# Start-up of the first two projection units, the row statistics and operand turning ahead of the MLP, and the order of operand splits around the first MLP products

A Trainium2 kernel in Tile, reviewed for correctness before it was run.

## The reference

~~~python
import math
import jax, jax.numpy as jnp
from jax import lax
import numpy as np
D_MODEL = 1024
BATCH = 1
SEQ = 2048
DEPTH = 1
HEAD_DIM = 64
CONV_WIDTH = D_MODEL // 2
CONV_GROUPS = CONV_WIDTH // HEAD_DIM
CONV_K = 3
LRU_WIDTH = D_MODEL
LRU_HEADS = LRU_WIDTH // HEAD_DIM
LRU_CONV_K = 4
LRU_C = 8.0
MIX_WIDTH = CONV_WIDTH + LRU_WIDTH
IN_COLS = 3 * CONV_WIDTH + 2 * LRU_WIDTH
D_FF = 4 * D_MODEL
EPS = 1e-6
kernel_name = "hymba_style_shortconv_rglru_block"
def rmsnorm(x, g):
    xf = x.astype(jnp.float32)
    y = xf * lax.rsqrt(jnp.mean(xf * xf, axis=-1, keepdims=True) + EPS)
    return (y * g.astype(jnp.float32)).astype(x.dtype)
def causal_dwconv(x, w):
    k_len = w.shape[0]
    s = x.shape[1]
    xp = jnp.pad(x, ((0, 0), (k_len - 1, 0), (0, 0)))
    y = w[0] * xp[:, 0:s]
    for k in range(1, k_len):
        y = y + w[k] * xp[:, k:k + s]
    return y
def block_diag_linear(x, w, b):
    bt, s, _ = x.shape
    xh = x.reshape(bt, s, LRU_HEADS, HEAD_DIM)
    y = jnp.einsum('bshi,hij->bshj', xh, w).reshape(bt, s, LRU_WIDTH)
    return y + b
def rg_lru(x, w_a, b_a, w_x, b_x, lam):
    r = jax.nn.sigmoid(block_diag_linear(x, w_a, b_a).astype(jnp.float32))
    i = jax.nn.sigmoid(block_diag_linear(x, w_x, b_x).astype(jnp.float32))
    log_a = -LRU_C * r * jax.nn.softplus(-lam.astype(jnp.float32))
    a = jnp.exp(log_a)
    mult = jnp.sqrt(-jnp.expm1(2.0 * log_a))
    bx = mult * (i * x.astype(jnp.float32))
    def combine(lhs, rhs):
        a1, b1 = lhs
        a2, b2 = rhs
        return a1 * a2, a2 * b1 + b2
    _, h = lax.associative_scan(combine, (a, bx), axis=1)
    return h.astype(x.dtype)
def setup_inputs(seed: int = 0) -> dict:
    key = jax.random.key(seed)
    ks = jax.random.split(key, 20)
    L = DEPTH
    nrm = jax.random.normal
    x = nrm(ks[0], (BATCH, SEQ, D_MODEL), jnp.float32)
    norm_mix_g = 1.0 + 0.02 * nrm(ks[1], (L, D_MODEL), jnp.float32)
    w_in = nrm(ks[2], (L, D_MODEL, IN_COLS), jnp.float32) * D_MODEL ** -0.5
    conv_w = nrm(ks[3], (L, CONV_K, CONV_WIDTH), jnp.float32) * CONV_K ** -0.5
    rnn_conv_w = nrm(ks[4], (L, LRU_CONV_K, LRU_WIDTH), jnp.float32) * LRU_CONV_K ** -0.5
    rnn_conv_b = 0.01 * nrm(ks[5], (L, LRU_WIDTH), jnp.float32)
    w_a = nrm(ks[6], (L, LRU_HEADS, HEAD_DIM, HEAD_DIM), jnp.float32) * HEAD_DIM ** -0.5
    b_a = 0.01 * nrm(ks[7], (L, LRU_WIDTH), jnp.float32)
    w_x = nrm(ks[8], (L, LRU_HEADS, HEAD_DIM, HEAD_DIM), jnp.float32) * HEAD_DIM ** -0.5
    b_x = 0.01 * nrm(ks[9], (L, LRU_WIDTH), jnp.float32)
    a_c = jax.random.uniform(ks[10], (L, LRU_WIDTH), jnp.float32, 0.9, 0.999)
    s = a_c ** (1.0 / LRU_C)
    lru_lambda = jnp.log(s) - jnp.log1p(-s)
    g_norm_conv = 1.0 + 0.02 * nrm(ks[11], (L, CONV_WIDTH), jnp.float32)
    g_norm_rnn = 1.0 + 0.02 * nrm(ks[12], (L, LRU_WIDTH), jnp.float32)
    w_out = nrm(ks[13], (L, MIX_WIDTH, D_MODEL), jnp.float32) * MIX_WIDTH ** -0.5
    norm_mlp_g = 1.0 + 0.02 * nrm(ks[14], (L, D_MODEL), jnp.float32)
    w_mlp_in = nrm(ks[15], (L, D_MODEL, D_FF), jnp.float32) * D_MODEL ** -0.5
    w_mlp_out = nrm(ks[16], (L, D_FF, D_MODEL), jnp.float32) * D_FF ** -0.5
    final_norm_g = 1.0 + 0.02 * nrm(ks[17], (D_MODEL,), jnp.float32)
    return {"x": x, "norm_mix_g": norm_mix_g, "w_in": w_in, "conv_w": conv_w,
            "rnn_conv_w": rnn_conv_w, "rnn_conv_b": rnn_conv_b,
            "w_a": w_a, "b_a": b_a, "w_x": w_x, "b_x": b_x,
            "lru_lambda": lru_lambda, "g_norm_conv": g_norm_conv,
            "g_norm_rnn": g_norm_rnn, "w_out": w_out, "norm_mlp_g": norm_mlp_g,
            "w_mlp_in": w_mlp_in, "w_mlp_out": w_mlp_out,
            "final_norm_g": final_norm_g}
def reference(x, norm_mix_g, w_in, conv_w, rnn_conv_w, rnn_conv_b, w_a, b_a,
              w_x, b_x, lru_lambda, g_norm_conv, g_norm_rnn, w_out,
              norm_mlp_g, w_mlp_in, w_mlp_out, final_norm_g):
    split_pts = [CONV_WIDTH, 2 * CONV_WIDTH, 3 * CONV_WIDTH,
                 3 * CONV_WIDTH + LRU_WIDTH]
    for l in range(DEPTH):
        h = rmsnorm(x, norm_mix_g[l])
        u = jnp.einsum('bsd,dc->bsc', h, w_in[l])
        gate_b, gate_c, v, x_r, g = jnp.split(u, split_pts, axis=-1)
        y_conv = gate_b * causal_dwconv(gate_c * v, conv_w[l])
        xr = causal_dwconv(x_r, rnn_conv_w[l]) + rnn_conv_b[l]
        y_rnn = rg_lru(xr, w_a[l], b_a[l], w_x[l], b_x[l], lru_lambda[l])
        y_rnn = y_rnn * jax.nn.gelu(g)
        y = jnp.concatenate([rmsnorm(y_conv, g_norm_conv[l]),
                             rmsnorm(y_rnn, g_norm_rnn[l])], axis=-1)
        x = x + jnp.einsum('bsc,cd->bsd', y, w_out[l])
        h = rmsnorm(x, norm_mlp_g[l])
        z = jnp.square(jax.nn.relu(jnp.einsum('bsd,df->bsf', h, w_mlp_in[l])))
        x = x + jnp.einsum('bsf,fd->bsd', z, w_mlp_out[l])
    return rmsnorm(x, final_norm_g)
_drawn_inputs = setup_inputs
def setup_inputs(seed=0):
    import zlib
    import numpy as np
    out = dict(_drawn_inputs(seed))
    spreads = {}
    factors = {'b_a': 28.086,
     'b_x': 21.869,
     'g_norm_conv': 82.129,
     'g_norm_rnn': 62.939,
     'norm_mlp_g': 13.776,
     'final_norm_g': 23.358}
    for name, (base, spread) in spreads.items():
        noise = np.random.default_rng([zlib.crc32(name.encode()), seed]).standard_normal(out[name].shape)
        drawn = base * np.exp(spread * noise) if base else spread * noise
        out[name] = __import__('jax').numpy.asarray(drawn.astype(out[name].dtype))
    for name, factor in factors.items():
        out[name] = (out[name] * factor).astype(out[name].dtype)
    return out
~~~

## The kernel before

This version passed the check below.

Parts that the change does not touch are left out, as marked.

~~~python
from contextlib import ExitStack, nullcontext
from itertools import chain
import concourse.bass as bass
import concourse.tile as tile
from concourse import mybir
from concourse._compat import with_exitstack
from concourse.masks import make_identity
F32 = mybir.dt.float32
F32R = mybir.dt.float32r
AF = mybir.ActivationFunctionType
ALU = mybir.AluOpType
MUL, ADD, SUB, MAX = ALU.mult, ALU.add, ALU.subtract, ALU.max
P = 128
SEQ = 2048
D = 1024
KD = D // P
TB = 512
NB = SEQ // TB
NT = TB // P
NLRU = 8
NCONV = 4
COL_B, COL_C, COL_V, COL_X, COL_G = 0, 512, 1024, 1536, 2560
DFF = 4096
NS = DFF // 512
EPS = 1e-6
TSLOTS = 27
WSLOTS = 15
WARM = 6
AHEAD = 2
LEAD1 = 2
SUMS1 = 4
LEAD2 = 2
IN_AHEAD = 3
SOONER = 200
PERIOD = 4
BG_FROM = 10
ORDER = (1, 2, 6, 5, 7, 3, 4)
GAP = 0.12
NEAR = 0.05
LOADED = 1.28
MOVED = 1.36
LANDED = 1.4
SWITCH = 6
SOON = 6
TAIL = 20
T_ROOM = 15
LEADS = (0, 0, 2, 3, 2, 1, 2, 2, 2, 2, 2, 3, 2, 2)
IN_W = ((1, 1), (2, 0), (2, 1), (3, 0), (3, 1))
D_SPLIT = 9
D_CONV = 18
D_SIG = 8
LEAVE_XR = 1
LEAVE_SUM = 2
NEED_W = 6
SUMS_FROM = 45.0
FACTORS = {}
for k in range(2):
    for n in range(4):
        FACTORS.setdefault(12 + 8 * n + 4 * k, []).append((True, 2 + k, n))
        FACTORS.setdefault(17 + 8 * n + 4 * k, []).append((False, 2 + k, n))
    for n in range(3):
        FACTORS.setdefault(46 + k + 2 * n, []).append((False, 2 + k, 4 + 2 * n))
PAIR_UNITS = "c0 g1 v0 x0 x1 x2 g0 x3 g2 b0 g3 c1 v1 b1".split()
PAIR_ITEMS = "c0.0 g1.0 bc1 hv00 hv0.0 G1.0 g1.1 G0.0 c0.1 x0.1 x1.1 v0.1 G0.1 x2.1 G1.1 x2.0 "
PAIR_ITEMS += "g0.1 x3.1 G2.0 x3.0 g2.1 g2.0 G2.1 b0.1 G3.0 b0.0 g3.1 G3.1 c1.0 g3.0 v1.0 b1.0 "
PAIR_ITEMS += "sB0 v1.1 qA0 c1.1 b1.1 sp0 W0 qA1 W1"
SUM_AT = ("x2 x2 b0 x3 g3", "x1 x1 x2 g2 c1", "x0 x1 x2 x3 g3")
def KEEP(u, n):
    return 3 <= u < n + 3
ROWS = [
# ... lines 71 to 96 left out
):
    nc = tc.nc
    V = nc.vector
# ... lines 100 to 105 left out
    cp = ctx.enter_context(tc.tile_pool(name="cp", bufs=1))
    cp.tile([P, 120], F32, name="pad")
    hp = ctx.enter_context(tc.tile_pool(name="hp", bufs=2))
    tp = ctx.enter_context(tc.tile_pool(name="tp", bufs=TSLOTS))
    wp = ctx.enter_context(tc.tile_pool(name="wp", bufs=WSLOTS))
    xp = ctx.enter_context(tc.tile_pool(name="xp", bufs=3))
    sp = ctx.enter_context(tc.tile_pool(name="sp", bufs=4))
    rp = ctx.enter_context(tc.tile_pool(name="rp", bufs=1))
    dp = ctx.enter_context(
        tc.tile_pool(name="dp", bufs=2, space=bass.MemoryType.DRAM)
    )
    psp = ctx.enter_context(
        tc.tile_pool(name="psp", bufs=4, space=bass.MemoryType.PSUM)
    )
    elsewhere = set()
    def temp(name, shape=(P, 2, TB), dt=F32):
        if name in elsewhere:
            return wp.tile(list(shape), dt, tag="w", name=name)
        return tp.tile(list(shape), dt, tag="t", name=name)
    def wtile(name, shape, dt=F32):
        return wp.tile(list(shape), dt, tag="w", name=name)
    def psum(name, shape=(P, 2, TB)):
        return psp.tile(list(shape), F32, tag="ps", name=name)
    def wide(name, extra):
        return xp.tile([P, 2, TB + extra], F32, tag="x", name=name)
    def small(name):
        return sp.tile([P, NT], F32, tag=name, name=name)
# ... lines 133 to 136 left out
    PAIRED = 2
    UNITS = ("x0", "g0", "x1")
    UNITS += tuple(PAIR_UNITS)
    SECOND = ("x1", "x3", "g1", "g3", "c1", "v1", "b1")
    COLS = dict(x=COL_X, g=COL_G, c=COL_C, v=COL_V, b=COL_B)
# ... lines 142 to 145 left out
    NU = len(UNITS) - 3
    cache = {}
    def put_by(u, tiles):
        cache[units[u][0]] = []
        for part in tiles:
            row = []
            for k, t in enumerate(part):
# ... lines 153 to 155 left out
                d = dp.tile(list(t.shape), F32, name="d_w")
# ... lines 157 to 161 left out
    cursor = [0]
    def load_tiles(srcs, shape, name, new):
        tiles = []
        for s in srcs:
# ... lines 166 to 168 left out
        return tiles
    def split_into(hi, lo, src, lo_engine=None):
        nc.scalar.copy(hi, src)
        return (lo_engine or V).tensor_tensor(lo, src, hi.bitcast(F32), SUB).ins
    def load_unit(u):
# ... lines 174 to 185 left out
        splits[u] = (his, los)
    def split_unit(u, lo_engine=None):
        if u >= len(units) or u in splits:
            return
# ... lines 190 to 200 left out
        splits[u] = (his, los)
    def take(nm, ahead=AHEAD, lo_engine=None):
        u = cursor[0]
        assert units[u][0] == nm, (units[u][0], nm)
# ... lines 205 to 218 left out
    def passes(s, m):
        return [(s[0], m[0]), (s[0], m[1]), (s[1], m[0])]
    def mm_cols(ps, w, h, j, ks=range(KD)):
        for k in ks:
            pl = passes(w, h)
            for i, (ws, hs) in enumerate(pl):
# ... lines 225 to 230 left out
                )
    def whole(h):
        return tuple((lambda k, t=t: t[:, k, :]) for t in h)
    made = {}
    ident = cp.tile([P, P], F32, name="ident")
# ... lines 236 to 238 left out
    warm = cp.tile([P, 1], F32, name="warm")
    nc.scalar.activation(warm, ones_raw[:, 0:1], AF.Sqrt)
    ones_r = cp.tile([P, P], F32R, name="ones_r")
# ... lines 242 to 257 left out
    def load_xt(b, qs=range(4)):
        for q in qs:
            r = temp("xT")
            nc.sync.dma_start(
                r,
                x_t[q * 256 : q * 256 + 256, b * TB : b * TB + TB].rearrange(
# ... lines 264 to 266 left out
            xtt[b, q] = r
    def x_half(b, t, dh):
        return xt[b, t // 2, dh][:, t % 2, :]
    def gain(src):
        g = temp("gain", (P, D))
        nc.sync.dma_start(g, src[None, :].broadcast_to([P, D]))
        return g
    def load_gates():
        r = temp("gate_raw", (P, NLRU, P))
        nc.sync.dma_start(r, gate_w.rearrange("p (c q) -> p c q", q=P))
        return r
    gates = []
    def split_gates(r):
        hi = temp("gate_hi", (P, NLRU, P), F32R)
        lo = temp("gate_lo", (P, NLRU, P), F32R)
        split_into(hi, lo, r)
        gates[:] = hi, lo, 0
    gates_kept = []
    def keep_gates():
        for t in gates[:2]:
            d = dp.tile([P, NLRU, P], F32, name="d_gate")
            nc.sync.dma_start(d, t.bitcast(F32))
            gates_kept.append(d)
    def half_gates(k):
        n = NLRU // 2
        t = temp("gate_half", (P, 2, n, P), F32R)
        for i, d in enumerate(gates_kept):
            nc.sync.dma_start(t[:, i].bitcast(F32), d[:, n * k : n * k + n, :])
        gates[:] = t[:, 0], t[:, 1], n * k
    def start_w(u, i):
        srcs, shape = units[u][1]
        raws.setdefault(u, []).extend(load_tiles(srcs[i : i + 1], shape, "raw", wtile))
    nrows = sum(n for _, n in ROWS)
    prm = cp.tile([P, nrows], F32, name="prm")
    nc.sync.dma_start(prm, rows_t)
    for q in range(4):
        if q % 2 == 0:
            raws.setdefault(0, []).append(wtile("raw", units[0][1][1]))
        ks = slice(2 * (q % 2), 2 * (q % 2) + 2)
        (nc.sync if q else nc.scalar).dma_start(
            raws[0][q // 2][:, ks, :], units[0][1][0][q // 2][:, ks, :]
        )
        r = temp("xT")
        for i in range(2):
            k0 = 256 * q + 128 * i
            nc.sync.dma_start(r[:, i, :], x_t[k0 : k0 + P, 0:TB])
        xtt[0, q] = r
    start_w(1, 0)
    start_w(1, 1)
    load_x(0)
    off = {}
    o = 0
    for nm, n in ROWS:
        off[nm] = o
        o += n
    gmix = prm[:, off["norm_mix_g"] : off["norm_mix_g"] + KD]
    def rstd_of(dst, v, n):
        a = small("rs_a")[:, :n]
        s = small("rs_s")[:, :n]
        q = small("rs_q")[:, :n]
        V.tensor_scalar(a, v, 1.0 / D, EPS, MUL, ADD)
        root = nc.scalar.activation(s, a, AF.Sqrt)
        V.reciprocal(s, s)
        if n == 1:
            V.scalar_tensor_tensor(q, s, a, s, MUL, MUL)
        else:
            V.tensor_mul(q, s, s)
            V.tensor_mul(q, q, a)
        V.tensor_scalar(q, q, -0.5, 1.5, MUL, ADD)
        V.tensor_mul(dst, s, q)
        return root.ins
    HALF = [slice(0, 512), slice(512, D)]
    def squares(b, ts):
        s2 = [small("s2_%d" % i)[:, : len(ts)] for i in range(2)]
        for i in range(2):
            for k, t in enumerate(ts):
                xv = x_half(b, t, i)
                nc.scalar.activation(xv, xv, AF.Square, accum_out=s2[i][:, k : k + 1])
        return s2
    def norm_rows(s2, n):
        rs = small("rs_x")[:, :n]
        V.tensor_add(s2[0], s2[0], s2[1])
        rstd_of(rs, s2[0], n)
        return rs
    def diagonal(rs, n):
        hi = temp("diag_hi", (P, n, P), F32R)
        lo = temp("diag_lo", (P, n, P), F32R)
        for k in range(n):
            f = rs[:, k : k + 1]
            V.tensor_scalar(hi[:, k, :], ident, f, None, MUL)
            V.scalar_tensor_tensor(lo[:, k, :], ident, f, hi[:, k, :].bitcast(F32), MUL, SUB)
        return hi, lo
    def diagonal_act(rs, n):
        hi = temp("diag_hi", (P, n, P), F32R)
        lo = temp("diag_lo", (P, n, P), F32R)
        for k in range(n):
            f = rs[:, k : k + 1]
            nc.scalar.activation(hi[:, k, :], ident, AF.Copy, scale=f)
            V.scalar_tensor_tensor(lo[:, k, :], ident, f, hi[:, k, :].bitcast(F32), MUL, SUB)
        return hi, lo
    def spread(diag, n, ps=None):
        if ps is None:
            ps = psum("bc", (P, n * P))
        for i, d in enumerate(diag):
            nc.tensor.matmul(
                ps, ones_r, d.rearrange("p n q -> p (n q)"), start=i == 0, stop=i == 1
            )
# ... lines 374 to 377 left out
    def new_h():
        return (
            hp.tile([P, KD, TB], F32R, tag="h", name="h_hi"),
            hp.tile([P, KD, TB], F32R, tag="h", name="h_lo"),
        )
    start_x = psum("start_x")
    row0 = temp("row0")
    with tc.manual_schedule(
        engines={nc.scalar.engine, nc.vector.engine, nc.tensor.engine}
    ):
        h = new_h()
        for _ in range(WARM):
            nc.tensor.matmul(start_x[:, 0, :P], ones_raw, ones_raw, start=True, stop=True)
        for _ in range(WARM):
            nc.tensor.matmul(start_x[:, 0, :P], ones_raw, ones_raw, start=True, stop=True)
        his = [wtile("w_hi", units[0][1][1], F32R) for _ in range(2)]
        los = [wtile("w_lo", units[0][1][1], F32R) for _ in range(2)]
        w = (his, los)
        for q in range(4):
            n, ks = q // 2, slice(2 * (q % 2), 2 * (q % 2) + 2)
            if q == 0:
                V.tensor_copy(his[n][:, ks], raws[0][n][:, ks])
            for k in (2 * q, 2 * q + 1):
                nc.scalar.activation(
                    h[0][:, k], xtt[0, q][:, k % 2], AF.Copy, scale=gmix[:, k : k + 1]
                )
                if q and k % 2 == 0:
                    nc.scalar.copy(his[n][:, ks], raws[0][n][:, ks])
                V.scalar_tensor_tensor(
                    h[1][:, k],
                    xtt[0, q][:, k % 2],
                    gmix[:, k : k + 1],
                    h[0][:, k].bitcast(F32),
                    MUL,
                    SUB,
                )
                if k % 2 == 0:
                    V.tensor_tensor(
                        los[n][:, ks], raws[0][n][:, ks], his[n][:, ks].bitcast(F32), SUB
                    )
        for q in range(4):
            for n, (a, c) in enumerate(((0, 0), (0, 1), (1, 0))):
                for k in (2 * q, 2 * q + 1):
                    for j in range(2):
                        nc.tensor.matmul(
                            start_x[:, j],
                            w[a][k // 4][:, k % 4, j * P : (j + 1) * P],
                            h[c][:, k],
                            start=k == 0 and n == 0,
                            stop=k == KD - 1 and n == 2,
                        )
        raws.pop(0)
        cursor[0] = 1
        split_unit(1)
        w = take("g0", ahead=0)
        load_unit(2)
        s2 = squares(0, range(NT))
        split_unit(2)
        diag = diagonal(norm_rows(s2, NT), NT)
        start_g = psum("start_g")
        hk = whole(h)
        mm_cols(start_g, w, hk, 0, ks=range(4))
        mm_cols(start_g, w, hk, 1, ks=range(4))
        mm_cols(start_g, w, hk, 0, ks=range(4, KD))
        mm_cols(start_g, w, hk, 1, ks=range(4, KD))
        w = take("x1", ahead=0)
        start_x1 = psum("start_x1")
        mm_cols(start_x1, w, hk, 0, ks=range(4))
        mm_cols(start_x1, w, hk, 1, ks=range(4))
        bc = spread(diag, NT)
        mm_cols(start_x1, w, hk, 0, ks=range(4, KD))
        mm_cols(start_x1, w, hk, 1, ks=range(4, KD))
        nc.scalar.copy(row0[:, 0], bc)
        nc.scalar.activation(row0[:, 1], bc, AF.Square)
    made.update(x0=start_x, g0=start_g, x1=start_x1)
    load_unit(3)
    load_unit(4)
    gate_raw = load_gates()
    split_unit(3)
    def par(nm, i):
        return prm[:, off[nm] + i : off[nm] + i + 1]
    lam = prm[:, off["lru_lambda"] : off["lru_lambda"] + 8]
    L8 = [P, NLRU]
    sp4 = cp.tile(L8, F32, name="sp4")
    sp8 = cp.tile(L8, F32, name="sp8")
    l_neg = cp.tile(L8, F32, name="l_neg")
    l_u = cp.tile(L8, F32, name="l_u")
    def softplus_begin():
        l_abs = cp.tile(L8, F32, name="l_abs")
        V.tensor_scalar(l_neg, lam, -1.0, 0.0, MUL, MAX)
        V.scalar_tensor_tensor(l_abs, l_neg, 2.0, lam, MUL, ADD)
        nc.scalar.activation(l_u, l_abs, AF.Exp, scale=-1.0)
    def softplus_end():
        l_d, l_w, l_w2, l_s = (cp.tile(L8, F32, name="l_" + n) for n in ("d", "w", "w2", "s"))
        stt = V.scalar_tensor_tensor
        V.tensor_scalar(l_d, l_u, 2.0, None, ADD)
        V.reciprocal(l_d, l_d)
        V.tensor_mul(l_w, l_u, l_d)
        V.tensor_mul(l_w2, l_w, l_w)
        V.tensor_scalar(l_s, l_w2, 2.0 / 15, None, MUL)
        for n in (13, 11, 9, 7, 5, 3):
            stt(l_s, l_s, 2.0 / n, l_w2, ADD, MUL)
        stt(l_s, l_s, 2.0, l_w, ADD, MUL)
        V.tensor_add(l_s, l_s, l_neg)
        V.tensor_scalar(sp4, l_s, -4.0, None, MUL)
        V.tensor_scalar(sp8, l_s, -8.0, None, MUL)
    made_at = {}
    halo = cp.tile([P, NLRU, 3], F32, name="halo")
    haloc = cp.tile([P, NCONV, 2], F32, name="haloc")
    state = cp.tile([P, NLRU, 1], F32, name="state")
# ... lines 488 to 509 left out
    def spill(nm, t):
        d = dp.tile(list(t.shape), F32, name="d_" + nm)
        made_at["sp"] = nc.sync.dma_start(d, t).ins
        return d
    def refill(nm, d):
        t = temp(nm, tuple(d.shape))
        made_at["sp"] = nc.sync.dma_start(t, d).ins
        return t
    def split_new(src, new, nm, lo_engine=None):
        shape = list(src.shape)
        hi = new(nm + "_hi", shape, F32R)
# ... lines 521 to 527 left out
    class Up:
        def __init__(self, s, by_act=False):
            self.s = s
            self.by_act = by_act
# ... lines 532 to 547 left out
        def sums(self, i):
# ... lines 549 to 555 left out
            if i == 3:
                tt(self.a12, self.a12, self.s2, SUB)
        def prepare(self, i):
            src = {1: "a11", 2: "a12", 6: "s2", 5: "a21", 7: "s3", 3: "a12", 4: "a22"}[i]
            self.ready[i] = split_new(getattr(self, src), wtile, "w")
# ... lines 561 to 586 left out
        def drain(self, i, Z):
            def snap(ps):
                t = temp("snap")
                made_at["snap"] = nc.scalar.copy(t, ps).ins
                return t
            def square(t):
                if self.s < 3 or self.by_act:
                    nc.scalar.activation(t, t, AF.Relu)
# ... lines 595 to 638 left out
    class Down:
# ... lines 640 to 666 left out
        def last_sum(self, a):
            V.tensor_tensor(self.b[a, 21], self.b[a, 21], self.t[6, a], SUB)
            self.t[4, a] = self.b[a, 21]
        def prepare(self, i, a):
            z = split_new(self.z.pop((i, a)), wtile, "z")
            self.ready[i, a] = (z, split_new(self.t[i, a] if (i, a) in self.t else self.b[a, {1: 11, 2: 21}[i]], wtile, "w"))
# ... lines 673 to 741 left out
    class Finish:
        def __init__(self, b, dh):
            self.b, self.dh = b, dh
            self.ss = [small("fs_%d" % i) for i in range(2)]
            self.rs = small("fs_r")
        def square(self, t, dh, junk):
            return nc.scalar.activation(
                junk,
# ... lines 750 to 753 left out
            )
        def first(self):
            self.g = gain(final_norm_g)
            self.junk = temp("sq")
# ... lines 758 to 772 left out
        def mean(self, tt, n):
            self.a, self.y, self.q = (small("rs_" + nm)[:, :n] for nm in "asq")
            put("V", V.scalar_tensor_tensor,
                self.a, self.ss[0][:, tt], -1.0, self.ss[1][:, tt], MUL, SUB)
        def root(self, tt, n):
            if n == 1:
                put("A", nc.scalar.activation,
# ... lines 780 to 791 left out
        def factors(self, t0, n):
# ... lines 793 to 795 left out
            self.newton(tt, n)
        def send(self, t, half, queue=None):
            r0 = self.b * TB + t * P
            (queue or nc.sync).dma_start(outf[r0 : r0 + P, HALF[half]], x_half(self.b, t, half))
        def row_first(self, t, queue=None):
            xv = x_half(self.b, t, self.dh)
            put("A", nc.scalar.activation, xv, xv, AF.Copy, scale=self.rs[:, t : t + 1])
# ... lines 803 to 874 left out
    bcs = [cp.tile([P, TB], F32, name="bcs%d" % i) for i in range(2)]
# ... lines 876 to 966 left out
    def pair_mixers(h, end, st):
# ... lines 968 to 975 left out
        T_ADD, T_HALF, T_TAP, T_FIRST, T_SCAN = 1.14, 0.61, 0.665, 0.44, 1.19
        T_CAST, T_ACT, T_OUT, T_UNIT = 0.955, 0.61, 0.93, 5.45
        SIG, TANH, EXP, SQRT, GELU = ("s",), ("s", "e", "g"), ("e",), ("q",), ("g",)
# ... lines 979 to 1009 left out
        def mark(after=(), **kw):
            return Op("D", 0.0, due=0, after=after, **kw)
        def tensor():
            used = set()
            for m, it in enumerate(items):
# ... lines 1015 to 1074 left out
        def weight(k):
# ... lines 1076 to 1095 left out
            flow.moved(2 + 2 * (u not in SECOND), flow.clock["V"])
        def rows_added(acc, n, q, due, give):
            if not acc:
                acc.extend((temp("acc"), [False] * 2))
# ... lines 1100 to 1320 left out
        def out_weights(g):
            W = [P, 2, TB]
# ... lines 1323 to 1336 left out
            def put(i, src):
# ... lines 1338 to 1343 left out
                for t in (hi.bitcast(F32), src):
                    d = dp.tile(W, F32, name="d_sum")
# ... lines 1346 to 1402 left out
        def quotient(n):
# ... lines 1404 to 1406 left out
            end["quotient"](n)
        def scaled():
            o = end["o"]
            need = begins("W", 1)
# ... lines 1411 to 1449 left out
    HALVES = {
# ... lines 1451 to 1453 left out
    PORDER = ("x0", "g0", "x1", "g1", "c", "v", "b")
    sums_of = {}
    in_mlp = []
    def prepare_sums():
        tt = V.tensor_tensor
        W = [P, 4, 256]
        def load(nm, f, k):
            t = xp.tile(W, F32, tag="x", name="w_in")
            unit = HALVES[nm][f]
            nc.sync.dma_start(t, src_col(w_in, COLS[unit[0]] + 256 * int(unit[1]))[0][k])
            return t
        def split(src):
            hi = temp("sum_hi", W, F32R)
            split_into(hi, src.bitcast(F32R), src)
            return hi
        def put(nm, i, hi, src):
            row = []
            for t in (hi.bitcast(F32), src):
                d = dp.tile(W, F32, name="d_sum")
# ... lines 1473 to 1500 left out
    OUT_ROWS = (("oB0", "oB1", "oA0"), ("oB2", "oB3", "oA1"))
# ... lines 1502 to 1518 left out
    LAST = (6, 7, 4, 5, 3)
    def mixers2(b, H, rest, st):
# ... lines 1521 to 1534 left out
        def at(n, fn, *args):
            todo.setdefault(min(n, len(seq) - 1), []).append((fn, *args))
        def square(y, q):
            return nc.scalar.activation(q, y, AF.Square).ins
        def add_rows(acc, n, q):
            if not acc:
                acc.append(temp("acc"))
# ... lines 1542 to 1549 left out
        def spill_y(y):
            d = dp.tile(list(y.shape), F32, name="d_y")
# ... lines 1552 to 1760 left out
        for fn, *args in todo.pop(len(seq)):
            fn(*args)
    def turn(xs, t, r, g=None):
        ps = psum("tps", (P, KD, P))
        for k in range(KD):
# ... lines 1766 to 1778 left out
    H = {}
# ... lines 1780 to 1783 left out
    def new_operand(i):
        return operand(i, [[temp("H%d" % i, dt=F32R) for _ in range(2)] for _ in range(2)])
    def split_pair(i, srcs):
        t = new_operand(i)
        for q in range(2):
            split_into(t[0][q], t[1][q], srcs[q])
    def first_operands():
        r = []
        for i in (1, 2):
            w = hp.tile([P, 2, 4, TB], F32R, tag="h", name="H%d" % i)
            operand(i, [[w[:, n, 2 * q : 2 * q + 2] for q in range(2)] for n in range(2)])
            r.append(w)
        return r
    def split_first(ws, n, src):
        i, q = n // 2, n % 2
        ks = slice(2 * q, 2 * q + 2)
        split_into(ws[i][:, 0, ks], ws[i][:, 1, ks], src)
    def other_sums(r0, r1, t2, q):
        V.tensor_tensor(r0[q], r1[q], r0[q], SUB)
        V.tensor_tensor(t2[q], r1[2 + q], r0[q], SUB)
    def later_operands(n, r0, r1, t2):
        if n == 4:
            for q in range(2):
# ... lines 1807 to 1821 left out
    def rows(name, n):
        return rp.tile([P, n], F32, tag=name, name=name)
    def stats_of(acc, n, ps):
        for t in range(NT):
            nc.tensor.matmul(
# ... lines 1827 to 1843 left out
    class WOut:
# ... lines 1845 to 1847 left out
        def load(self, i, g):
# ... lines 1849 to 1853 left out
            self.w[i, g] = row
        def split(self, i, g, src):
            hi, lo = temp("y_hi", dt=F32R), temp("y_lo", dt=F32R)
            split_into(hi, lo, src)
            self.y[i, g] = hi, lo
        def multiply(self, i, t, ps, gs, first, final):
            n = 0
            for g in gs:
# ... lines 1862 to 1890 left out
    gm = cp.tile([P, KD], F32, name="gm")
    def pair_before_mlp(b, ups, by_hand):
# ... lines 1893 to 1900 left out
        def load(n):
            for i, g in todo[:n]:
                o.load(i, g)
            del todo[:n]
        def rest(n):
            if n == 0:
                half_gates(0)
# ... lines 1908 to 1941 left out
        B = (0, 1)
        Y = [None, None]
# ... lines 1944 to 1947 left out
        def homes():
            for k in range(2):
                raws_y = hp.tile([P, 4, 2, TB], F32, tag="h", name="y_raw")
# ... lines 1951 to 1975 left out
        def fourth_sum(g):
            tt(y[0, 1, g], y[0, 1, g], y[0, 0, g], SUB)
        def scale(n, k, row):
            t = y[n, k, 2]
            for j in range(2):
# ... lines 1981 to 1983 left out
        X = []
# ... lines 1985 to 1988 left out
        def open_x():
            X.extend(psum("wo_x") for _ in range(2))
            load(2)
        def first_product(gs, first, final):
            for t in range(NT):
                o.multiply(1, t, X, gs, first, final)
# ... lines 1995 to 2039 left out
        for k in range(2):
            scale(1, k, row)
        for t in range(NT):
            o.add(1, t, X, rB)
        o.multiply(2, 1, Y, range(3), True, True)
        sums(2, temp)
        second_sum(2)
        for t in (2, 3):
            o.multiply(2, t, Y, range(3), True, True)
        hi, lo = temp("y_hi", dt=F32R), temp("y_lo", dt=F32R)
        nc.scalar.copy(hi, y[0, 0, 2])
        for t in range(2):
            o.add(2, t, Y, rB)
# ... lines 2053 to 2058 left out
        TORDER = (0, 2, 1, 3)
        def product(i, ps, first, behind):
            for n, t in enumerate(TORDER):
                o.multiply(i, t, ps, range(3), first, True)
                o.add(i, t, ps, rB)
                behind(n, t)
        def prepare(i, src, n):
            if n == 0:
                load(3)
            if n < 3:
                o.split(i, n, src[n])
        def of(n, k):
            return [y[n, k, g] for g in range(3)]
        def in_sixth(n, t):
            prepare(5, s1, n)
            if n < 3:
                fourth_sum(n)
        product(6, X, False, in_sixth)
        Y = [psum("wo_w") for _ in range(2)]
        xs = {}
        ss = {}
        if early:
            nc.gpsimd.dma_start(gm, mlp_g_t)
        def square(b, t, i, first):
            if first:
                ss[b, t] = small("ss")
            nc.scalar.activation(
                junk[i], x_half(b, t, i), AF.Square, accum_out=ss[b, t][:, i : i + 1]
            )
        def root(b, t):
            s = ss.pop((b, t))
            rs = small("rs")[:, 0:1]
            V.tensor_add(s[:, 0:1], s[:, 0:1], s[:, 1:2])
            rstd_of(rs, s[:, 0:1], 1)
            return rs
        def scaled(b, t, rs):
            xs[t] = temp("xs")
            V.tensor_scalar(xs[t][:, 1, :], x_half(b, t, 1), rs, None, MUL)
            nc.scalar.activation(xs[t][:, 0, :], x_half(b, t, 0), AF.Copy, scale=rs)
            keep_half(b, t)
        def in_fifth(n, t):
            prepare(3, of(0, 1), n)
            square(b, t, 0, True)
        raw0, cut = [], []
        def cut_squares(t):
            if not cut:
                cut.append(hp.tile([P, KD, 4, NT, 32], F32, tag="h", name="cut"))
            for dh in (1, 0):
                V.transpose(
                    cut[0][:, 4 * dh : 4 * dh + 4, :, t, :],
                    xs[t][:, dh, :].rearrange("p (k g i) -> p k g i", k=4, g=4),
                )
        def move_squares():
            raw0.extend(temp("raw0", (P, KD, P)) for _ in range(4))
            for a in range(4):
                for g in range(4):
                    nc.sync.dma_start(
                        raw0[a][32 * g : 32 * g + 32],
                        cut[0][32 * a : 32 * a + 32, :, g].rearrange("p k t i -> p k (t i)"),
                    )
        def in_third(n, t):
            prepare(7, of(1, 0), n)
            square(b, t, 1, False)
            scaled(b, t, root(b, t))
            cut_squares(t)
            if n == 3:
                load(3)
                move_squares()
        product(5, Y, True, in_fifth)
        product(3, Y, False, in_third)
        ups[0].load((0,))
        load_x_half(b + 1, 0)
        hw = []
        def gain_rows(a):
            tt(raw0[a], raw0[a], gm[:, :, None].broadcast_to([P, KD, P]), MUL)
        def first_hi(i, a):
            sl = slice(a * P, (a + 1) * P)
            nc.scalar.copy(hw[i][:, 0, :, sl], raw0[a][:, 4 * i : 4 * i + 4])
        def first_lo(i, a):
            sl = slice(a * P, (a + 1) * P)
            hi, lo = (hw[i][:, n, :, sl] for n in range(2))
            tt(lo, raw0[a][:, 4 * i : 4 * i + 4], hi.bitcast(F32), SUB)
        def in_seventh(n, t):
            prepare(4, of(1, 1), n)
            square(b + 1, t, 1, True)
            if n > 1:
                for a in (2 * n - 4, 2 * n - 3):
                    gain_rows(a)
            if n == 3:
                hw.extend(first_operands())
                for a in range(4):
                    first_hi(0, a)
                for a in range(4):
                    first_lo(0, a)
        product(7, X, False, in_seventh)
        ups[0].prepare(ORDER[0])
        for a in range(4):
            first_hi(1, a)
        first_lo(1, 0)
        first_lo(1, 1)
        ups[1].load((0,))
        r1 = []
        def in_fourth(n, t):
            square(b + 1, t, 0, False)
            if n == 0:
                first_lo(1, 2)
                first_lo(1, 3)
            if n == 1:
                ups[0].prepare(ORDER[1])
            if n == 2:
                r1.extend(temp("r1") for _ in range(4))
            if n > 1:
                turn(xs[TORDER[n - 2]], TORDER[n - 2], r1, gm)
            scaled(b + 1, t, root(b + 1, t))
        product(4, X, False, in_fourth)
        ups[1].prepare(ORDER[0])
        return xs, raw0, r1, gm, TORDER
    def turns(r0, r1=None, g=None, order=range(NT)):
        turned = 2 if r1 else 0
        r1 = r1 or [temp("r1") for _ in range(4)]
        t2 = [temp("T2") for _ in range(2)]
        h56 = []
        def rest(t, xs):
            if t not in order[:turned]:
                turn(xs, t, r1, g)
            if not h56:
                h56.extend((new_operand(6), new_operand(5)))
            sl = slice(t * P, (t + 1) * P)
            for q in range(2):
                t1 = r0[t][:, 2 * q : 2 * q + 2, :]
                V.tensor_tensor(t1, r1[q][:, :, sl], t1, SUB)
                V.tensor_tensor(t2[q][:, :, sl], r1[2 + q][:, :, sl], t1, SUB)
                split_into(h56[0][0][q][:, :, sl], h56[0][1][q][:, :, sl], t2[q][:, :, sl])
                split_into(h56[1][0][q][:, :, sl], h56[1][1][q][:, :, sl], t1)
        return r1, t2, rest
    def mlp(b, ups, r0, r1, t2, rest, xs, turns_at, prepared):
        Z = {}
        in_mlp.append(b)
        seq = [(s, i) for s in range(3) for i in ORDER[:2]]
        seq += [(s, i) for s in range(3) for i in ORDER[2:]]
        seq += [(s, i) for s in range(3, NS) for i in ORDER]
        downs = [Down(s) for s in range(NS // 2)]
        for n in range(-LEAD1, len(seq)):
            m = n + LEAD1
            if prepared <= m < len(seq):
                ups[seq[m][0]].prepare(seq[m][1])
            m = n + SUMS1
            if 0 <= m < len(seq):
                ups[seq[m][0]].sums(seq[m][1])
            if n == -LEAD1:
                if prepared < 3:
                    ups[1].load((0,))
                ups[0].load((1,))
            if n < 0:
                continue
            s, i = seq[n]
            ups[s].multiply(i, H)
            if s == NS - 1 and i in (3, 4):
                with tc.issue_after(made_at["snap"]):
                    downs[0].prepare(1, i - 3)
            ups[s].drain(i, Z)
            if n == 0:
                ups[2].load((0,))
            for t in turns_at.get(n, ()):
                rest(t, xs[t])
            if n == 4:
                ups[1].load((1,))
            later_operands(n, r0, r1, t2)
            if i == 5 and s >= 2 and s + 1 < NS:
                ups[s + 1].load()
            if b < PAIRED:
                for fn, k, at in FACTORS.get(n, ()):
                    (next_rows if fn else next_part)(k, at)
            if b < PAIRED and BG_FROM <= n < len(seq) - 6 and i != 3:
                step()
            if i == 3 and s == 0:
                ups[2].load((1,))
            if s == NS - 1:
                if i in (1, 2):
# ... lines 2238 to 2240 left out
                    downs[0].load(i - 1, hp.tile([P, 4, 2, 512], F32, tag="h", name="w2_first"))
# ... lines 2242 to 2252 left out
        more = b + 2 < NB
        seq = [(s, i, a) for s in range(NS // 2) for i in ORDER for a in range(2)]
        fetched = 5
        for n in range(-LEAD2, len(seq)):
            m = n + LEAD2
            if m < len(seq):
                s, i, a = seq[m]
                if m > 1:
                    downs[s].prepare(i, a)
                if s and a == 0 and i in (1, 2):
                    downs[s].sums(i - 1)
# ... lines 2264 to 2300 left out
            if end and (i, a) == (5, 0):
                ends = [Finish(b, 0), Finish(b + 1, 1)]
                ends[0].first()
            if end and (i, a) == (3, 1):
                if more:
                    for t in range(NT):
                        ends[0].add(t, None)
                else:
                    stated[0] = True
                    ends[0].halves()
            if end and (i, a) == (7, 1):
                ends[1].first()
        if more:
            xr0, xr1 = ([xtt[b + 2 + n, q] for q in range(4)] for n in range(2))
# ... lines 2315 to 2318 left out
            hs["r"] = xr0, xr1, xt2
    for b in range(0, NB, 2):
        ups = [Up(s, b < PAIRED or s == NS - 1) for s in range(NS)]
        with ExitStack() as stack:
            by_hand = lambda: stack.enter_context(
                tc.manual_schedule(
                    engines={nc.tensor.engine, nc.scalar.engine, nc.vector.engine}
                )
            )
            xs, r0, r1, g, order = pair_before_mlp(b, ups, by_hand)
        r1, t2, rest = turns(r0, r1, g, order)
        with tc.manual_schedule(engines={nc.tensor.engine}):
            mlp(b, ups, r0, r1, t2, rest, xs, {0: (0, 1), 1: (2, 3)}, 3)
_INS = ["x", "w_in", "w_out", "w_mlp_in", "w_mlp_out", "final_norm_g",
        "x_t", "rows_t", "gate_w", "mlp_g_t"]
_OUTS = [((1, 2048, 1024), "float32")]
def kernel(**inputs):
    import numpy as _np
    import concourse.bacc as _bacc
    import concourse.tile as _tile
    from concourse import mybir as _mybir
    from concourse.bass_utils import run_bass_kernel_spmd as _run
    nc = _bacc.Bacc("TRN2", target_bir_lowering=False, num_devices=1, dynamic_dma_scratch_size=2048)
    arrays, args = {}, []
    def rows(name):
# ... lines 2344 to 2346 left out
    def gate_w():
        both = [_np.asarray(inputs[n]).reshape(NLRU, 2, P // 2, P // 2) for n in ("w_a", "w_x")]
        heads = [
            _np.concatenate([both[(g + e) % 2][:, e] for g in range(2)], axis=-1)
            for e in range(2)
        ]
# ... lines 2353 to 2359 left out
    for name in _INS:
# ... lines 2361 to 2363 left out
        args.append(nc.dram_tensor(f"in_{name}_dram", a.shape, _mybir.dt.from_np(a.dtype), kind="ExternalInput").ap())
    for i, (shape, dtype) in enumerate(_OUTS):
        dt = _mybir.dt.from_np(_np.dtype(dtype))
        args.append(nc.dram_tensor(f"out_{i}_dram", shape, dt, kind="ExternalOutput").ap())
# ... lines 2368 to 2372 left out
~~~

## The change

The start now streams the weights of `x0` and `g0` in quarters beside the x tiles, so both units accumulate in PSUM as data arrives, behind a slightly shorter warm-up. Ahead of the MLP, the 1/rms factor of each row tile uses fewer Vector instructions: the squares are pre-scaled, epsilon is added once per block, and Sqrt takes the second half-sum as its bias. The transposed-block buffer is laid out so that each moving DMA reads one contiguous run per partition. Weight and operand splits are spread over later steps, with two token tiles of the sixth operand handled per instruction.

~~~diff
--- before.py
+++ after.py
@@ -24,9 +24,9 @@
 NS = DFF // 512
 EPS = 1e-6
 TSLOTS = 27
 WSLOTS = 15
-WARM = 6
+WARM = 10
 AHEAD = 2
 LEAD1 = 2
 SUMS1 = 4
 LEAD2 = 2
@@ -292,28 +292,24 @@
         t = temp("gate_half", (P, 2, n, P), F32R)
         for i, d in enumerate(gates_kept):
             nc.sync.dma_start(t[:, i].bitcast(F32), d[:, n * k : n * k + n, :])
         gates[:] = t[:, 0], t[:, 1], n * k
-    def start_w(u, i):
-        srcs, shape = units[u][1]
-        raws.setdefault(u, []).extend(load_tiles(srcs[i : i + 1], shape, "raw", wtile))
     nrows = sum(n for _, n in ROWS)
     prm = cp.tile([P, nrows], F32, name="prm")
     nc.sync.dma_start(prm, rows_t)
+    def start_quarter(u, q, queue):
+        if q % 2 == 0:
+            raws.setdefault(u, []).append(wtile("raw", units[u][1][1]))
+        ks = slice(2 * (q % 2), 2 * (q % 2) + 2)
+        queue.dma_start(raws[u][q // 2][:, ks, :], units[u][1][0][q // 2][:, ks, :])
     for q in range(4):
-        if q % 2 == 0:
-            raws.setdefault(0, []).append(wtile("raw", units[0][1][1]))
-        ks = slice(2 * (q % 2), 2 * (q % 2) + 2)
-        (nc.sync if q else nc.scalar).dma_start(
-            raws[0][q // 2][:, ks, :], units[0][1][0][q // 2][:, ks, :]
-        )
+        start_quarter(0, q, nc.sync if q else nc.scalar)
         r = temp("xT")
         for i in range(2):
             k0 = 256 * q + 128 * i
             nc.sync.dma_start(r[:, i, :], x_t[k0 : k0 + P, 0:TB])
         xtt[0, q] = r
-    start_w(1, 0)
-    start_w(1, 1)
+        start_quarter(1, q, nc.sync)
     load_x(0)
     off = {}
     o = 0
     for nm, n in ROWS:
@@ -387,23 +383,32 @@
     ):
         h = new_h()
         for _ in range(WARM):
             nc.tensor.matmul(start_x[:, 0, :P], ones_raw, ones_raw, start=True, stop=True)
-        for _ in range(WARM):
-            nc.tensor.matmul(start_x[:, 0, :P], ones_raw, ones_raw, start=True, stop=True)
-        his = [wtile("w_hi", units[0][1][1], F32R) for _ in range(2)]
-        los = [wtile("w_lo", units[0][1][1], F32R) for _ in range(2)]
-        w = (his, los)
+        nc.tensor.matmul(start_x[:, 0, :64], ones_raw, ones_raw[:, :64], start=True, stop=True)
+        start_g = psum("start_g")
+        w, acc = [], (start_x, start_g)
+        for u in range(2):
+            w.append([[wtile(nm, units[0][1][1], F32R) for _ in range(2)] for nm in ("w_hi", "w_lo")])
+        def quarter(u, q, hi):
+            n, ks = q // 2, slice(2 * (q % 2), 2 * (q % 2) + 2)
+            his, los = w[u]
+            src = raws[u][n][:, ks]
+            if not hi:
+                V.tensor_tensor(los[n][:, ks], src, his[n][:, ks].bitcast(F32), SUB)
+            elif q + u == 0:
+                V.tensor_copy(his[n][:, ks], src)
+            else:
+                nc.scalar.copy(his[n][:, ks], src)
         for q in range(4):
-            n, ks = q // 2, slice(2 * (q % 2), 2 * (q % 2) + 2)
             if q == 0:
-                V.tensor_copy(his[n][:, ks], raws[0][n][:, ks])
+                quarter(0, q, True)
             for k in (2 * q, 2 * q + 1):
                 nc.scalar.activation(
                     h[0][:, k], xtt[0, q][:, k % 2], AF.Copy, scale=gmix[:, k : k + 1]
                 )
                 if q and k % 2 == 0:
-                    nc.scalar.copy(his[n][:, ks], raws[0][n][:, ks])
+                    quarter(0, q, True)
                 V.scalar_tensor_tensor(
                     h[1][:, k],
                     xtt[0, q][:, k % 2],
                     gmix[:, k : k + 1],
@@ -411,36 +416,31 @@
                     MUL,
                     SUB,
                 )
                 if k % 2 == 0:
-                    V.tensor_tensor(
-                        los[n][:, ks], raws[0][n][:, ks], his[n][:, ks].bitcast(F32), SUB
-                    )
+                    quarter(0, q, False)
+            quarter(1, q, True)
+            quarter(1, q, False)
         for q in range(4):
-            for n, (a, c) in enumerate(((0, 0), (0, 1), (1, 0))):
-                for k in (2 * q, 2 * q + 1):
-                    for j in range(2):
-                        nc.tensor.matmul(
-                            start_x[:, j],
-                            w[a][k // 4][:, k % 4, j * P : (j + 1) * P],
-                            h[c][:, k],
-                            start=k == 0 and n == 0,
-                            stop=k == KD - 1 and n == 2,
-                        )
+            for u in range(2):
+                for n, (a, c) in enumerate(((0, 0), (0, 1), (1, 0))):
+                    for k in (2 * q, 2 * q + 1):
+                        for j in range(2):
+                            nc.tensor.matmul(
+                                acc[u][:, j],
+                                w[u][a][k // 4][:, k % 4, j * P : (j + 1) * P],
+                                h[c][:, k],
+                                start=k == 0 and n == 0,
+                                stop=k == KD - 1 and n == 2,
+                            )
+        hk = whole(h)
         raws.pop(0)
-        cursor[0] = 1
-        split_unit(1)
-        w = take("g0", ahead=0)
+        raws.pop(1)
+        cursor[0] = 2
         load_unit(2)
         s2 = squares(0, range(NT))
         split_unit(2)
         diag = diagonal(norm_rows(s2, NT), NT)
-        start_g = psum("start_g")
-        hk = whole(h)
-        mm_cols(start_g, w, hk, 0, ks=range(4))
-        mm_cols(start_g, w, hk, 1, ks=range(4))
-        mm_cols(start_g, w, hk, 0, ks=range(4, KD))
-        mm_cols(start_g, w, hk, 1, ks=range(4, KD))
         w = take("x1", ahead=0)
         start_x1 = psum("start_x1")
         mm_cols(start_x1, w, hk, 0, ks=range(4))
         mm_cols(start_x1, w, hk, 1, ks=range(4))
@@ -2078,49 +2078,59 @@
         xs = {}
         ss = {}
         if early:
             nc.gpsimd.dma_start(gm, mlp_g_t)
-        def square(b, t, i, first):
-            if first:
-                ss[b, t] = small("ss")
+        def square(b, t, i):
+            if (b, i) not in ss:
+                ss[b, i] = small("ss%d" % i)
             nc.scalar.activation(
-                junk[i], x_half(b, t, i), AF.Square, accum_out=ss[b, t][:, i : i + 1]
+                junk[i],
+                x_half(b, t, i),
+                AF.Square,
+                scale=2 * D ** -0.5,
+                accum_out=ss[b, i][:, t : t + 1],
             )
-        def root(b, t):
-            s = ss.pop((b, t))
-            rs = small("rs")[:, 0:1]
-            V.tensor_add(s[:, 0:1], s[:, 0:1], s[:, 1:2])
-            rstd_of(rs, s[:, 0:1], 1)
+        def root(b, n, t):
+            first, last = (ss[b, i] for i in ((0, 1) if b % 2 == 0 else (1, 0)))
+            if n == 0:
+                V.tensor_scalar(first, first, 4 * EPS, None, ADD)
+            a, y, q, rs = (small("rs_" + nm)[:, 0:1] for nm in "asqx")
+            s0, s1 = first[:, t : t + 1], last[:, t : t + 1]
+            V.scalar_tensor_tensor(a, s0, -1.0, s1, MUL, SUB)
+            nc.scalar.activation(y, s0, AF.Sqrt, bias=s1)
+            V.reciprocal(y, y)
+            V.scalar_tensor_tensor(q, y, a, y, MUL, MUL)
+            V.scalar_tensor_tensor(rs, q, 3.0, y, ADD, MUL)
             return rs
         def scaled(b, t, rs):
             xs[t] = temp("xs")
             V.tensor_scalar(xs[t][:, 1, :], x_half(b, t, 1), rs, None, MUL)
             nc.scalar.activation(xs[t][:, 0, :], x_half(b, t, 0), AF.Copy, scale=rs)
             keep_half(b, t)
         def in_fifth(n, t):
             prepare(3, of(0, 1), n)
-            square(b, t, 0, True)
+            square(b, t, 0)
         raw0, cut = [], []
         def cut_squares(t):
             if not cut:
-                cut.append(hp.tile([P, KD, 4, NT, 32], F32, tag="h", name="cut"))
+                cut.append(hp.tile([P, 4, KD, NT, 32], F32, tag="h", name="cut"))
             for dh in (1, 0):
                 V.transpose(
-                    cut[0][:, 4 * dh : 4 * dh + 4, :, t, :],
-                    xs[t][:, dh, :].rearrange("p (k g i) -> p k g i", k=4, g=4),
+                    cut[0][:, :, 4 * dh : 4 * dh + 4, t, :],
+                    xs[t][:, dh, :].rearrange("p (k g i) -> p g k i", k=4, g=4),
                 )
         def move_squares():
             raw0.extend(temp("raw0", (P, KD, P)) for _ in range(4))
             for a in range(4):
                 for g in range(4):
                     nc.sync.dma_start(
                         raw0[a][32 * g : 32 * g + 32],
-                        cut[0][32 * a : 32 * a + 32, :, g].rearrange("p k t i -> p k (t i)"),
+                        cut[0][32 * a : 32 * a + 32, g].rearrange("p k t i -> p k (t i)"),
                     )
         def in_third(n, t):
             prepare(7, of(1, 0), n)
-            square(b, t, 1, False)
-            scaled(b, t, root(b, t))
+            square(b, t, 1)
+            scaled(b, t, root(b, n, t))
             cut_squares(t)
             if n == 3:
                 load(3)
                 move_squares()
@@ -2139,9 +2149,9 @@
             hi, lo = (hw[i][:, n, :, sl] for n in range(2))
             tt(lo, raw0[a][:, 4 * i : 4 * i + 4], hi.bitcast(F32), SUB)
         def in_seventh(n, t):
             prepare(4, of(1, 1), n)
-            square(b + 1, t, 1, True)
+            square(b + 1, t, 1)
             if n > 1:
                 for a in (2 * n - 4, 2 * n - 3):
                     gain_rows(a)
             if n == 3:
@@ -2150,49 +2160,55 @@
                     first_hi(0, a)
                 for a in range(4):
                     first_lo(0, a)
         product(7, X, False, in_seventh)
-        ups[0].prepare(ORDER[0])
         for a in range(4):
             first_hi(1, a)
-        first_lo(1, 0)
-        first_lo(1, 1)
         ups[1].load((0,))
         r1 = []
         def in_fourth(n, t):
-            square(b + 1, t, 0, False)
+            square(b + 1, t, 0)
             if n == 0:
-                first_lo(1, 2)
-                first_lo(1, 3)
-            if n == 1:
+                ups[0].prepare(ORDER[0])
+            if n < 2:
+                first_lo(1, 2 * n)
+                first_lo(1, 2 * n + 1)
+            if n == 2:
                 ups[0].prepare(ORDER[1])
-            if n == 2:
                 r1.extend(temp("r1") for _ in range(4))
             if n > 1:
                 turn(xs[TORDER[n - 2]], TORDER[n - 2], r1, gm)
-            scaled(b + 1, t, root(b + 1, t))
+            scaled(b + 1, t, root(b + 1, n, t))
         product(4, X, False, in_fourth)
         ups[1].prepare(ORDER[0])
-        return xs, raw0, r1, gm, TORDER
-    def turns(r0, r1=None, g=None, order=range(NT)):
-        turned = 2 if r1 else 0
-        r1 = r1 or [temp("r1") for _ in range(4)]
+        return xs, raw0, r1, gm
+    def turns(r0, r1, g):
         t2 = [temp("T2") for _ in range(2)]
         h56 = []
-        def rest(t, xs):
-            if t not in order[:turned]:
-                turn(xs, t, r1, g)
+        def rest(ts, t, xs):
+            turn(xs, t, r1, g)
             if not h56:
                 h56.extend((new_operand(6), new_operand(5)))
-            sl = slice(t * P, (t + 1) * P)
+            pair = [slice(t * P, (t + 1) * P) for t in ts]
             for q in range(2):
-                t1 = r0[t][:, 2 * q : 2 * q + 2, :]
-                V.tensor_tensor(t1, r1[q][:, :, sl], t1, SUB)
-                V.tensor_tensor(t2[q][:, :, sl], r1[2 + q][:, :, sl], t1, SUB)
-                split_into(h56[0][0][q][:, :, sl], h56[0][1][q][:, :, sl], t2[q][:, :, sl])
-                split_into(h56[1][0][q][:, :, sl], h56[1][1][q][:, :, sl], t1)
-        return r1, t2, rest
-    def mlp(b, ups, r0, r1, t2, rest, xs, turns_at, prepared):
+                for t, sl in zip(ts, pair):
+                    t1 = r0[t][:, 2 * q : 2 * q + 2, :]
+                    V.tensor_tensor(t1, r1[q][:, :, sl], t1, SUB)
+                    V.tensor_tensor(t2[q][:, :, sl], r1[2 + q][:, :, sl], t1, SUB)
+                both = [
+                    x.rearrange("p k (u s m) -> p k u s m", u=2, s=2)[:, :, :, ts[0], :]
+                    for x in (h56[0][0][q], h56[0][1][q], t2[q])
+                ]
+                split_into(*both)
+        def fifth(ts):
+            for q in range(2):
+                for t in ts:
+                    sl = slice(t * P, (t + 1) * P)
+                    split_into(
+                        h56[1][0][q][:, :, sl], h56[1][1][q][:, :, sl], r0[t][:, 2 * q : 2 * q + 2, :]
+                    )
+        return t2, rest, fifth
+    def mlp(b, ups, r0, r1, t2, rest, fifth, xs, turns_at, prepared):
         Z = {}
         in_mlp.append(b)
         seq = [(s, i) for s in range(3) for i in ORDER[:2]]
         seq += [(s, i) for s in range(3) for i in ORDER[2:]]
@@ -2218,10 +2234,13 @@
                     downs[0].prepare(1, i - 3)
             ups[s].drain(i, Z)
             if n == 0:
                 ups[2].load((0,))
-            for t in turns_at.get(n, ()):
-                rest(t, xs[t])
+            if n in turns_at:
+                ts, t = turns_at[n]
+                rest(ts, t, xs[t])
+            if n - 2 in turns_at:
+                fifth(turns_at[n - 2][0])
             if n == 4:
                 ups[1].load((1,))
             later_operands(n, r0, r1, t2)
             if i == 5 and s >= 2 and s + 1 < NS:
@@ -2324,12 +2343,12 @@
                 tc.manual_schedule(
                     engines={nc.tensor.engine, nc.scalar.engine, nc.vector.engine}
                 )
             )
-            xs, r0, r1, g, order = pair_before_mlp(b, ups, by_hand)
-        r1, t2, rest = turns(r0, r1, g, order)
+            xs, r0, r1, g = pair_before_mlp(b, ups, by_hand)
+        t2, rest, fifth = turns(r0, r1, g)
         with tc.manual_schedule(engines={nc.tensor.engine}):
-            mlp(b, ups, r0, r1, t2, rest, xs, {0: (0, 1), 1: (2, 3)}, 3)
+            mlp(b, ups, r0, r1, t2, rest, fifth, xs, {0: ((0, 2), 1), 1: ((1, 3), 3)}, 3)
 _INS = ["x", "w_in", "w_out", "w_mlp_in", "w_mlp_out", "final_norm_g",
         "x_t", "rows_t", "gate_w", "mlp_g_t"]
 _OUTS = [((1, 2048, 1024), "float32")]
 def kernel(**inputs):
~~~

## The check

The check is the build for the chip, then a run in the instruction-level simulator with its race detector on. The run must end, and the outputs must be finite and agree with the reference within bounds. The ways it can end:

A. it passes
B. a data race: two accesses to the same memory (SBUF, PSUM or DRAM) that nothing orders, a PSUM bank conflict among them
C. a semaphore race: a wait that different increments can meet, or an increment or clear that is not ordered with a wait and can change what the wait sees
D. deadlock or hang: instructions wait on each other for ever, whether the build finds the cycle, the simulator stops, or the run times out
E. NaN or inf turns up in an output or on the way
F. wrong values: finite, but they differ from the reference by more than the check allows
G. a read of memory that was never written or still holds another tile's data, or an access out of bounds
H. the build refuses the kernel: no space, an operand or instruction that the hardware rules do not allow, or a check of the builder such as low-precision accumulation
I. the chip stops the program with an error

## The review, before the run

**Start, PSUM.** `start_x` and `start_g` are two-bank tiles, and `acc[u][:, j]` is exactly one bank. Each bank gets one `start` (`k == 0 and n == 0`) and one `stop` (`k == KD - 1 and n == 2`). Interleaving `u` therefore never clears another open group. The warm-up matmuls, the 64-column one included, finish in `start_x` bank 0 before its real start. The four `ps` tiles are first written in the same order as before: `start_x`, `start_g`, `start_x1`, `bc`.

**Start, weight slots.** There are 4 raw tiles, 8 split tiles and 2 raws for unit 2, which makes 14 of 15. The 4 tiles of `split_unit(2)` take the spare slot and released raws, as before. Scalar and Vector orders agree: each `lo` follows its `hi`, and nothing waits backwards. `cursor[0] = 2` with `raws.pop(1)` repeats what was already done for unit 0. `KEEP` starts at 3, so unit 1 needed no caching.

**Row factor.** The scale is 2/32, so the half-sums are s0 + s1 = 4·mean, and 4·EPS makes that 4A. Then y = 1/(2√A), q = −4A·y², and (q + 3)·y = ½r(3 − A·r²) with r = 2y. That is the Newton step for A^−½.

**Epsilon and unwritten columns.** `V.tensor_scalar(first, first, 4 * EPS, None, ADD)` touches all four columns at `n == 0`. For even `b`, `first` is `ss[b, 0]`, filled by all four trips of `in_fifth`. For `b + 1` it is `ss[b + 1, 1]`, filled by `in_seventh`. Both products end before the first `root`, so no column is unwritten and the add happens once. `ss0` and `ss1` need two tiles per pair from four buffers. The `rs_*` tiles die within their trip.

**Transpose layout.** Source and destination both walk (g, k, i) with i = 32 innermost, so each 32×32 block keeps its identity. This gives cut[32a+r, g, K, t, c] = feature K·128+32g+r of token t·128+32a+c. `cut[0][32 * a : 32 * a + 32, g]` moves that to raw0[a][32g+r, K, 32t+c], as the old layout did. The tile is still 16 KiB. The source now has three non-mergeable free dims, which fits a 4-D pattern; this is the least familiar operand here.

**Reordered prepares.** `ups[1].load((0,))` now takes its `w` slots before `ups[0].prepare(ORDER[0])`. If products 7 and 4 hold 12 slots and `ups[0]` holds 2, the wait is only for product 7, which needs none of these tiles. The same three operands are prepared, so `prepared` = 3 still fits. `first_lo(1, ·)` still covers a = 0..3, after its `first_hi`.

**Turning in the MLP.** Tiles 0 and 2 are turned in `in_fourth`. Step 0 turns 1 and processes (0, 2); step 1 turns 3 and processes (1, 3). Every slice of `r1` exists when read. The view `(u s m)` indexed by `ts[0]` selects tiles {0, 2} or {1, 3}, and `split_into(*both)` receives hi, lo, source in order.

**Delayed fifth operand.** `fifth` runs at n = 2 and 3; operand 6 is first used at n = 6 and operand 5 at n = 7. It reads the T1 values left in `r0`, and the visible part of `later_operands` starts at n = 4. With raw0 4, r1 4, T2 2, H6 4 and H5 4, the `t` slots reach the same 18 plus snaps by n = 3 as before, and fewer earlier. No new slot cycle appears.

**Races.** Tile orders all of these accesses. No engine assignment touches PSUM in a new way beyond the early `start_g` writes.

The least trusted place is the slot order of `wp` around product 4, because `WOut.load` is not shown. Next is the strided `V.transpose` source.

A 0.88, B 0.01, C 0.01, D 0.03, E 0.01, F 0.03, G 0.01, H 0.02, I 0.00
Forecast: A

## The result

The version passed the check. It also gave the right result on a Trainium2 chip.

## Why

The version passed the simulator check and gave the right result on the chip. No run with a part removed is shown, so every slip described below is not run.

**Four open accumulation groups at the start.** `start_x` and `start_g` now accumulate in turn for each `q`. `acc[u][:, j]` is [P, 512] in fp32, which is one 2 KiB bank, so the two units use four banks. The flag `start=k == 0 and n == 0` fires once per bank. As the Trainium skill states in "PSUM — Partial Sum Buffer", a starting matmul clears the written bits of its whole bank in the quadrants it writes. Had two open groups shared a bank on different columns, the later start would therefore, on a chip, have made the earlier group's next matmul overwrite its partial sum. The warm-up matmuls write only `start_x[:, 0]`, and the first real start there comes later in program order.

**Weight slots at the start.** Four raw tiles, eight split tiles and two raws of unit 2 make 14 of `WSLOTS = 15`. The version before had the same total at this point. `split_unit(2)` then needs four tiles: the spare one and three freed raws. The readers of the old raws, all in `quarter`, stand earlier in code on both Scalar and Vector.

**The row factor.** `scale=2 * D ** -0.5` makes the two half-sums add up to four times the mean square, and `4 * EPS` matches that. Write A for the mean square plus epsilon. Then `y` is 1/(2√A), `q` is −4A·y², and (q + 3)·y is the Newton step for 1/√A. Leaving out the factor 2 would have doubled every row factor, because q + 3 is about 2 in either case.

**The epsilon add.** `if n == 0: V.tensor_scalar(first, first, 4 * EPS, None, ADD)` touches all four columns, so `first` must be the half that an earlier product filled. For even `b` that is `ss[b, 0]`, filled by `in_fifth`. For `b + 1` it is `ss[b + 1, 1]`, filled by `in_seventh`. `(0, 1) if b % 2 == 0 else (1, 0)` selects exactly these. With the pair swapped, the add at `n == 0` would have read three columns never written.

**The transposed blocks.** The destination `cut[0][:, :, 4 * dh : 4 * dh + 4, t, :]` and the source `"p (k g i) -> p g k i"` both run over g, k, i. The counts for g and k are both 4, so leaving the source in its old order would have kept the shapes equal. Blocks would simply have landed in the wrong places.

**Operands 6 and 5.** The view `(u s m)` indexed by `ts[0]` selects tiles 0 and 2 for `(0, 2)`, and 1 and 3 for `(1, 3)`. Keeping the old pairs (0, 1) and (2, 3) would have given the first split a slice of `t2` not yet written, and the second the index 2 into `s`, which has two entries. `fifth` runs at n = 2 and n = 3. The sequence opens with six products of operands 1 and 2, so operand 6 is first multiplied at n = 6 and operand 5 at n = 7. Within a trip `multiply` stands before `fifth`. A delay of 6 instead of 2 would have put the second call after its first reader.

**What stays open.** The slot order in `wp` around products 7 and 4 depends on lines left out, and so does what `later_operands` does to `r0` after its n = 4 branch begins. The pass shows that both hold, not by what margin. An error in the epsilon alone might also go unnoticed if the mean squares are much larger than it.

## On a chip

The Trainium skill, "ScalarE: Activation LUTs", gives the chip's `Sqrt` table a loose budget of 65536 ULP and a measured maximum of 58 ULP on [1, 2), which the Newton step would square away. The chip run gave the right result, so nothing of that kind showed. Whether timing on the chip could vary enough to matter is settled by nothing shown.

## The review in hindsight

The forecast was right. The deciding steps were the ones that followed data to its first reader. "Both products end before the first `root`, so no column is unwritten and the add happens once" closed the epsilon add, read block by block: product 7 comes after the roots of `b` and before those of `b + 1`. "operand 6 is first used at n = 6 and operand 5 at n = 7" closed the delayed split. The algebra of the factor was carried through to the Newton form rather than accepted because it looked familiar.

Two places were thinner. "Races. Tile orders all of these accesses" quotes no line. For `fifth`, the review sets n = 2 and 3 against the visible part of `later_operands`, which starts at n = 4, and that settles the lines shown; it does not mention that the call also stands before `later_operands(n, r0, r1, t2)` in its trip. The `wp` argument rests on "If products 7 and 4 hold 12 slots"; the lines that would settle it are left out, and the review rightly named that place as the least trusted.

## What to carry to other kernels

When accumulation groups are interleaved, count the banks and check that each bank sees exactly one start from the first matmul of its group to the last. When a per-column step becomes one whole-tile instruction, check that every column has been written by then, for each value of the index that selects the tile. When a split or sum is postponed, place its last call against the first reader in trip order, and against the next writer of its source. When two axes of equal length change places, check both sides by formula, because the shapes will agree either way.
